# A change to a kernel

A Trainium2 kernel in Tile. Each change is traced through the code before it is run; then its result is given, and at the end why.

## The inputs

From the reference program:

~~~python
D_MODEL = 1024
BATCH = 1
SEQ = 256
DEPTH = 2
GRID_W = 64
CTX_LEN = 256
D_FF = 2816
N_MOD = 9
N_BRANCH = 3
FOURIER_GROUPS = 4
FOURIER_CH = 64
RET_HEADS = 6
RET_QK = 32
RET_V = 64
RET_CHUNK = 128
DIFF_HEADS = 6
DIFF_QK = 32
DIFF_V = 64
Q_BLOCK = 128
ROPE_BASE = 10000.0
EPS = 1e-6
F_W = FOURIER_GROUPS * FOURIER_CH
RET_QW = RET_HEADS * RET_QK
RET_VW = RET_HEADS * RET_V
DIFF_QW = DIFF_HEADS * 2 * DIFF_QK
DIFF_VW = DIFF_HEADS * DIFF_V
D_IN = F_W + 2 * RET_QW + 2 * RET_VW + 2 * DIFF_QW + DIFF_VW + N_BRANCH * D_MODEL
kernel_name = "hybrid_fourier_retention_diffattn_dit"
_drawn_inputs = setup_inputs
def setup_inputs(seed: int = 0) -> dict:
    key = jax.random.key(seed)
    ks = jax.random.split(key, 20)
    f32 = jnp.float32
    def nrm(k, shape, scale):
        return jax.random.normal(k, shape, f32) * scale
    base_logit = jnp.log(2.0 ** (5.0 + jnp.arange(RET_HEADS, dtype=f32)) - 1.0)
    return {
        "x": nrm(ks[0], (BATCH, SEQ, D_MODEL), 1.0),
        "c": nrm(ks[1], (BATCH, D_MODEL), 1.0),
        "ctx": nrm(ks[2], (BATCH, CTX_LEN, D_MODEL), 1.0),
        "c_ctx": nrm(ks[3], (D_MODEL,), 1.0),
        "w_ada": nrm(ks[4], (DEPTH, D_MODEL, N_MOD * D_MODEL), 0.5 * D_MODEL ** -0.5),
        "b_ada": nrm(ks[5], (DEPTH, N_MOD * D_MODEL), 0.02),
        "norm_g": 1.0 + nrm(ks[6], (DEPTH, 3, D_MODEL), 0.02),
        "ffn_w1": nrm(ks[7], (DEPTH, 2, D_MODEL, D_FF), D_MODEL ** -0.5),
        "ffn_w3": nrm(ks[8], (DEPTH, 2, D_MODEL, D_FF), D_MODEL ** -0.5),
        "ffn_w2": nrm(ks[9], (DEPTH, 2, D_FF, D_MODEL), D_FF ** -0.5),
        "w_in": nrm(ks[10], (DEPTH, D_MODEL, D_IN), D_MODEL ** -0.5),
        "ret_decay_logit": base_logit + nrm(ks[11], (DEPTH, 2, RET_HEADS), 0.01),
        "diff_lambda": nrm(ks[12], (DEPTH, 4, DIFF_QK), 0.1),
        "diff_subln": 1.0 + nrm(ks[13], (DEPTH, DIFF_V), 0.02),
        "w_branch_f": nrm(ks[14], (DEPTH, F_W, D_MODEL), F_W ** -0.5),
        "w_branch_r": nrm(ks[15], (DEPTH, RET_VW, D_MODEL), RET_VW ** -0.5),
        "w_branch_d": nrm(ks[16], (DEPTH, DIFF_VW, D_MODEL), DIFF_VW ** -0.5),
        "w_out": nrm(ks[17], (DEPTH, D_MODEL, D_MODEL), D_MODEL ** -0.5),
        "final_g": 1.0 + nrm(ks[18], (D_MODEL,), 0.02),
    }
def setup_inputs(seed=0):
    import zlib
    import numpy as np
    out = dict(_drawn_inputs(seed))
    spreads = {}
    factors = {'norm_g': 5.538, 'diff_subln': 26.972, 'final_g': 8.547}
    for name, (base, spread) in spreads.items():
        noise = np.random.default_rng([zlib.crc32(name.encode()), seed]).standard_normal(out[name].shape)
        drawn = base * np.exp(spread * noise) if base else spread * noise
        out[name] = jnp.asarray(drawn.astype(out[name].dtype))
    for name, factor in factors.items():
        out[name] = (out[name] * factor).astype(out[name].dtype)
    return out
~~~

## The kernel

This version passes the check below. Parts that the changes do not touch are left out, as marked.

~~~python
import math
from contextlib import ExitStack
from itertools import zip_longest
import numpy as np
import concourse.bass as bass
import concourse.tile as tile
from concourse import mybir
from concourse._compat import with_exitstack
F32 = mybir.dt.float32
F32R = mybir.dt.float32r
AF = mybir.ActivationFunctionType
ALU = mybir.AluOpType
AX = mybir.AxisListType
P = 128
D = 1024
KD = D // P
L = 256
NTOK = 2 * L
DEPTH = 2
DFF = 2816
KF = DFF // P
NMOD = 9
GRID_W = 64
HEADS = 6
QK = 32
DV = 64
EPS = 1e-6
SCALE = QK ** -0.5
O_F, O_RQ, O_RK, O_RV, O_RG, O_DQ, O_DK, O_DV, O_GT = 0, 256, 448, 640, 1024, 1408, 1792, 2176, 2560
def _constants():
# ... lines 31 to 33 left out
    def swap(half):
        m = np.zeros((P, P), f32)
        for p in range(P):
            m[p ^ half, p] = 1.0
        return m
    out["k_perm"] = np.stack([swap(16), swap(8)], 1)
    def inv(dim):
        return (10000.0 ** (-(np.arange(0, dim, 2, dtype=f32) / f32(dim)).astype(np.float64))).astype(f32)
    t = np.arange(L)
    p = np.arange(P)
# ... lines 44 to 64 left out
    out["k_dftl"] = np.ascontiguousarray(cl.reshape(2, P, 2, L).transpose(1, 0, 2, 3)).astype(f32)
    return out
@with_exitstack
def dit_kernel(ctx: ExitStack, tc: tile.TileContext, I: dict, out: bass.AP):
    nc = tc.nc
    v, s, te, gp, sy = nc.vector, nc.scalar, nc.tensor, nc.gpsimd, nc.sync
    const = ctx.enter_context(tc.tile_pool(name="const", bufs=1))
    xp = ctx.enter_context(tc.tile_pool(name="xp", bufs=1))
    hp = ctx.enter_context(tc.tile_pool(name="hp", bufs=1))
    wr = ctx.enter_context(tc.tile_pool(name="wr", bufs=4))
    wh = ctx.enter_context(tc.tile_pool(name="wh", bufs=4))
    sm = ctx.enter_context(tc.tile_pool(name="sm", bufs=2))
    ps = ctx.enter_context(tc.tile_pool(name="ps", bufs=2, space=bass.MemoryType.PSUM))
    def psum(name):
        return ps.tile([P, 2, 512], F32, tag="ps", name=name)
    def psum_bg(name):
        return ps.tile([P, 2, 512], F32, tag="psf", name=name)
    def cload(name, shape):
        t = const.tile(shape, F32, name=name)
        sy.dma_start(t, I[name])
        return t
    ident = cload("k_ident", [P, P])
    rows = sm.tile([72, P], F32, tag="brow", name="rows", bufs=1)
    sy.dma_start(rows[0:8], I["c"].rearrange("b (k p) -> (b k) p", p=P))
    sy.dma_start(rows[8:16], I["c_ctx"].rearrange("(k p) -> k p", p=P))
    sy.dma_start(rows[16:64], I["norm_g"].rearrange("l n (k p) -> (l n k) p", p=P))
    sy.dma_start(rows[64:72], I["final_g"].rearrange("(k p) -> k p", p=P))
    ones = const.tile([P, P], F32, name="ones")
    v.memset(ones, 1.0 / D)
    bones = const.tile([P, P], F32, name="bones")
    v.memset(bones, 0.0)
    for i in range(2):
        v.memset(bones[DV * i:DV * (i + 1), DV * i:DV * (i + 1)], 1.0 / DV)
    ones32 = const.tile([P, 32], F32, name="ones32")
    v.memset(ones32, 1.0)
    eps = const.tile([P, 1], F32, name="eps")
    v.memset(eps, EPS)
    X = [xp.tile([P, KD, NTOK], F32, tag="x", name="xT")]
    dram = ctx.enter_context(tc.tile_pool(name="dram", bufs=1, space=bass.MemoryType.DRAM))
    colT = const.tile([P, 72], F32, name="colT")
    pt = psum("pt_rows")
    te.transpose(pt[:, 0, 0:72], rows[0:72, :], ident[0:72, 0:72])
    v.tensor_copy(colT, pt[:, 0, 0:72])
    cs = const.tile([P, KD, 2], F32, name="cs")
    s.activation(cs, colT[:, 0:16].rearrange("p (t k) -> p k t", t=2), AF.Silu)
    ng = colT[:, 16:64].rearrange("p (l n k) -> p l n k", l=2, n=3)
    fg = colT[:, 64:72]
    modT, biasT = [], []
    for l in range(DEPTH):
        modT.append(const.tile([P, NMOD, KD, 2], F32, name=f"modT{l}"))
        biasT.append(const.tile([P, NMOD * KD], F32, name=f"biasT{l}"))
    amod = [const.tile([P, 3, KD, 2], F32, name=f"amod{l}") for l in range(DEPTH)]
    gmod = [const.tile([P, 2, KD, 2], F32, name=f"gmod{l}") for l in range(DEPTH)]
    def load_bias(l):
        br = sm.tile([72, P], F32, tag="brow", name=f"brow{l}", bufs=1)
        sy.dma_start(br, I["b_ada"][l].rearrange("(k p) -> k p", p=P))
        pb = psum_bg(f"pb{l}")
        te.transpose(pb[:, 0, 0:72], br, ident[0:72, 0:72])
        v.tensor_copy(biasT[l], pb[:, 0, 0:72])
    def modulated(l, m):
        if m % 3 == 1:
            n = m // 3
            v.scalar_tensor_tensor(amod[l][:, n], modT[l][:, m], 1.0, ng[:, l, n].unsqueeze(2).to_broadcast([P, KD, 2]),
                                   op0=ALU.add, op1=ALU.mult)
        if m in (2, 8):
            v.tensor_scalar_mul(gmod[l][:, m // 8], modT[l][:, m], 0.5)
    def ada_first(l, hf, pool, c32):
        pa = psum_bg(f"pa{l}")
        for k in range(KD):
            w = wr.tile([P, 2, 512], F32, tag="wr", name="wada")
            sy.dma_start(w, I["w_ada"][l, k * P:(k + 1) * P, 0:2 * D]
                         .rearrange("p (m h c) -> p m h c", m=2, h=2)[:, :, hf])
            for m in range(2):
                te.matmul(pa[32 * m:32 * m + 32, 0, :], c32[:, k, :], w[:, m], start=(k == 0), stop=(k == KD - 1),
                          tile_position=(0, 32 * m))
            yield
        mrow = pool.tile([64, 512], F32, tag="mrow", name="mrow")
        v.tensor_copy(mrow, pa[0:64, 0, :])
# ... lines 143 to 149 left out
        v.scalar_tensor_tensor(amod[l][:, 0, k4], modT[l][:, 1, k4], 1.0,
                               ng[:, l, 0, k4].unsqueeze(2).to_broadcast([P, 4, 2]), op0=ALU.add, op1=ALU.mult)
        yield
    def ada(l, m, pool):
        acc = pool.tile([P, 2, D], F32, tag="aacc", name="aacc")
        for k in range(KD):
            w = wr.tile([P, D], F32, tag="wr", name="wada")
            sy.dma_start(w, I["w_ada"][l, k * P:(k + 1) * P, m * D:(m + 1) * D])
            for t in range(2):
                if k == 0:
                    v.tensor_scalar_mul(acc[:, t], w, cs[:, k, t:t + 1])
                else:
                    v.scalar_tensor_tensor(acc[:, t], w, cs[:, k, t:t + 1], acc[:, t], op0=ALU.mult, op1=ALU.add)
            yield
        pa = psum_bg(f"pa{l}_{m}")
        for q in range(4):
            te.matmul(pa[32 * q:32 * q + 32, 0, :], ones32, acc[:, q % 2, (q // 2) * 512:(q // 2 + 1) * 512],
                      start=True, stop=True, tile_position=(0, 32 * q))
        mrow = pool.tile([P, 512], F32, tag="mrow", name="mrow")
# ... lines 169 to 175 left out
        modulated(l, m)
        yield
    pending = []
    def background(n):
        while n > 0 and pending:
            try:
                next(pending[0])
                n -= 1
            except StopIteration:
                pending.pop(0)
    def weave(main, fill, share):
        due = 0.0
        live = True
        for _ in main:
            due += share
            while live and due >= 1:
                due -= 1
                live = next(fill, "end") != "end"
        for _ in fill:
            pass
    def split(srcs, nk, n, own=None):
        pool, tag = own or (wh, "w")
        raw = wr.tile([P, nk, n], F32, tag="wr", name="wraw")
        o = 0
        for src in srcs:
            wd = src.shape[-1]
            sy.dma_start(raw[:, :, o:o + wd], src)
            o += wd
        if tag == "v":
            hi, lo = (pool.tile([P, 3, NTOK], F32R, tag=f"v{i}", name=x).rearrange("p a b -> p (a b)")[:, 0:nk * n]
                      .rearrange("p (k n) -> p k n", k=nk) for i, x in enumerate(("whi", "wlo")))
        else:
            hi = pool.tile([P, nk, n], F32R, tag=tag + "hi", name="whi")
            lo = pool.tile([P, nk, n], F32R, tag=tag + "lo", name="wlo")
        split_act(hi, lo, raw)
        return hi, lo
    def rowsof(w, k0, nk, c0, n):
        return w[k0 * P:(k0 + nk) * P, c0:c0 + n].rearrange("(k p) n -> p k n", p=P)
    def mm3(o, wt, k, c0, x, start, stop):
        hi, lo = wt
        xh, xl = x
        a, b = hi[:, k, c0:c0 + P], lo[:, k, c0:c0 + P]
        te.matmul(o, a, xh, start=start, stop=False)
        te.matmul(o, a, xl, start=False, stop=False)
        te.matmul(o, b, xh, start=False, stop=stop)
    def split_act(hi, lo, src):
        s.copy(hi, src)
        v.tensor_tensor(lo, src, hi.bitcast(F32), ALU.subtract)
    def rsqrt(y, t, ms):
        s.activation(y, ms, AF.Abs_reciprocal_sqrt, bias=eps)
        v.tensor_tensor(t, y, y, ALU.mult)
        v.scalar_tensor_tensor(t, ms, EPS, t, op0=ALU.add, op1=ALU.mult)
        v.tensor_scalar(t, t, -0.5, 1.5, op0=ALU.mult, op1=ALU.add)
        v.tensor_tensor(y, y, t, ALU.mult)
    class Stats:
        def __init__(self, name):
            self.name, self.n = name, [0, 0]
            self.acc = sm.tile([P, NTOK], F32, tag="acc", name=f"acc_{name}", bufs=1)
            self.rstd = sm.tile([P, NTOK], F32, tag="rstd", name=f"rstd_{name}", bufs=1)
        def add(self, k, t):
# ... lines 236 to 238 left out
            else:
                sq = sm.tile([P, L], F32, tag="sq", name="sq")
# ... lines 241 to 243 left out
            if self.n[t] == KD:
                ms = psum(f"ms_{self.name}{t}")[:, 0, 0:L]
                te.matmul(ms, ones, self.acc[:, c], start=True, stop=True)
                tmp = sm.tile([P, L], F32, tag="sq", name="rtmp")
                rsqrt(self.rstd[:, c], tmp, ms)
    def norm_mod(st, l, n, nt, hhi, hlo, ks=range(KD)):
        for t in range(nt // L):
            c = slice(t * L, (t + 1) * L)
            for k in ks:
                h = sm.tile([P, L], F32, tag="h", name="h")
                v.tensor_tensor(h, X[0][:, k, c], st.rstd[:, c], ALU.mult)
                s.activation(h, h, AF.Identity, scale=amod[l][:, n, k, t:t + 1], bias=modT[l][:, 3 * n, k, t:t + 1])
                split_act(hhi[:, k, c], hlo[:, k, c], h)
    def residual(gate, d, t, acc):
        c = slice(t * L, (t + 1) * L)
        v.scalar_tensor_tensor(X[0][:, d, c], acc[:, c], gate[:, d, t:t + 1], X[0][:, d, c],
                               op0=ALU.mult, op1=ALU.add)
    def product(acc, chunks, x, nt, apart=False, outer=False, tiles=2):
        xh, xl = x
        last = chunks[-1][1] + chunks[-1][2] - 1
        for c in ([slice(t * L, (t + 1) * L) for t in range(nt // L)] if apart else [slice(0, nt)]):
            for ms in ([(m,) for m in range(tiles)] if outer else [range(tiles)]):
                for wt, k0, n in chunks:
                    for k in range(n):
                        for m in ms:
                            mm3(acc[:, m, c], wt, k, m * P, (xh[:, k0 + k, c], xl[:, k0 + k, c]),
                                k0 + k == 0, k0 + k == last)
            yield
    def run(gen):
        for _ in gen:
            pass
    def new_h(name):
        return (hp.tile([P, KD, NTOK], F32R, tag="hhi", name=f"hhi_{name}"),
                hp.tile([P, KD, NTOK], F32R, tag="hlo", name=f"hlo_{name}"))
    def load(w, kt, c0, r0=0, pool=None, tags=()):
        return [(split([rowsof(w, r0 + k, min(4, kt - k), c0, 2 * P)], min(4, kt - k), 2 * P,
                       pool and (pool, tags[k // 4])), k, min(4, kt - k))
                for k in range(0, kt, 4)]
    def to_residual(w, kt, x, nt, gate, st, pool, tags, r0=0):
        for cg in range(4):
            acc = psum("py")
# ... lines 285 to 291 left out
            else:
                for k in range(0, kt, 4):
                    n = min(4, kt - k)
                    wt = split([rowsof(w, r0 + k, n, cg * 2 * P, 2 * P)], n, 2 * P)
                    for i in range(n):
                        for m in range(2):
                            mm3(acc[:, m, 0:nt], wt, i, m * P, (x[0][:, k + i, 0:nt], x[1][:, k + i, 0:nt]),
                                k + i == 0, k + i == kt - 1)
                    yield
                for t in range(nt // L):
                    for d in range(2):
                        residual(gate, 2 * cg + d, t, acc[:, d])
                        if st is not None:
                            st.add(2 * cg + d, t)
    def ffn(l, f, nt, st, mods, rest=None):
# ... lines 307 to 312 left out
        with tc.tile_pool(name=f"ffn{l}{f}", bufs=1) as fp:
            steps = (ada(*m, fp) for m in mods)
            pending[:] = [x for x in steps]
            total = len(mods) * (KD + 1)
            state = [0, 0]
            def tick():
                state[0] += 1
                want = min(total, -(-total * state[0] // 56))
                background(want - state[1])
                state[1] = max(want, state[1])
            for half, (g0, g1) in enumerate(((0, 6), (6, 11))):
                nk = 2 * (g1 - g0)
                ghi = fp.tile([P, 12, NTOK], F32R, tag="ghi", name="ghi")
                glo = fp.tile([P, 12, NTOK], F32R, tag="glo", name="glo")
                for g in range(g0, g1):
                    p1, p3 = psum("p1"), psum_bg("p3")
                    if g == 0 and rest is not None:
                        for k0 in (0, 4):
                            wts = [split([rowsof(w, k0, 4, 0, 2 * P)], 4, 2 * P) for w in (w1, w3)]
                            for _ in zip(rest, range(KD if k0 == 0 else 1)):
                                pass
                            norm_mod(st, l, 2 * f, nt, hhi, hlo, range(k0, k0 + 4))
# ... lines 335 to 340 left out
                    elif g == 0:
                        for _ in zip_longest(*[product(acc, c, (hhi, hlo), nt, apart=True) for acc, c in zip((p1, p3), first)]):
                            pass
                    else:
                        for acc, w in ((p1, w1), (p3, w3)):
                            run(product(acc, load(w, KD, g * 2 * P), (hhi, hlo), nt))
                            tick()
                            tick()
                    j = slice(2 * (g - g0), 2 * (g - g0) + 2)
                    gt = fp.tile([P, 2, NTOK], F32, tag="gt", name="gt")[:, :, 0:nt]
                    s.activation(gt, p1[:, :, 0:nt], AF.Silu)
                    v.tensor_tensor(gt, gt, p3[:, :, 0:nt], ALU.mult)
                    split_act(ghi[:, j, 0:nt], glo[:, j, 0:nt], gt)
                for _ in to_residual(w2, nk, (ghi, glo), nt, gmod[l][:, f], st if half else None, fp, ("a", "b", "c"), 2 * g0):
                    tick()
        return st
    mixer_consts = {}
    def load_mixer_consts():
        mixer_consts.update(perm=cload("k_perm", [P, 2, P]), rope=cload("k_rope", [P, 4, L]),
                            dist=cload("k_dist", [P, 384]))
    lgs, lams, slns = [], [], []
    def mixer_scalars(l):
        z = sm.tile([P, 12], F32, tag="z", name="z")
        sy.dma_start(z, I["ret_decay_logit"][l].rearrange("a h -> (a h)").unsqueeze(0).to_broadcast([P, 12]))
        e = sm.tile([P, 12], F32, tag="z1", name="z1")
        v.tensor_scalar_mul(e, z, -1.0)
        v.tensor_tensor(e, e, z, ALU.min)
        s.activation(e, e, AF.Exp)
        r = sm.tile([P, 12], F32, tag="z2", name="z2")
        v.tensor_scalar_add(r, e, 2.0)
        v.reciprocal(r, r)
        v.tensor_tensor(r, r, e, ALU.mult)
        r2 = sm.tile([P, 12], F32, tag="z3", name="z3")
        v.tensor_tensor(r2, r, r, ALU.mult)
        q = sm.tile([P, 12], F32, tag="z4", name="z4")
        v.memset(q, 1.0 / 17)
        for i in range(7, -1, -1):
            v.tensor_tensor(q, q, r2, ALU.mult)
            v.tensor_scalar_add(q, q, 1.0 / (2 * i + 1))
        v.tensor_tensor(q, q, r, ALU.mult)
        lg = const.tile([P, 4, 12], F32, name=f"lg{l}")
        v.tensor_scalar_min(z, z, 0.0)
        v.scalar_tensor_tensor(lg[:, 0], q, -2.0, z, op0=ALU.mult, op1=ALU.add)
        v.tensor_scalar_mul(lg[:, 1], lg[:, 0], -1.0)
        v.tensor_scalar_mul(lg[:, 2], lg[:, 0], float(L))
        lgs.append(lg)
        lv = sm.tile([P, 4, QK], F32, tag="lv", name="lv")
        sy.dma_start(lv, I["diff_lambda"][l].rearrange("a d -> (a d)").unsqueeze(0).to_broadcast([P, 4 * QK]))
        pr = sm.tile([P, 2, QK], F32, tag="lvp", name="lvp")
        v.tensor_tensor(pr, lv[:, 0:4:2], lv[:, 1:4:2], ALU.mult)
        ls = sm.tile([P, 2], F32, tag="lvs", name="lvs")
        v.reduce_sum(ls, pr, axis=AX.X)
        s.activation(ls, ls, AF.Exp)
        lam_init = 0.8 - 0.6 * math.exp(-0.3 * l)
        nlam = const.tile([P, 1], F32, name=f"nlam{l}")
        v.tensor_tensor(nlam, ls[:, 1:2], ls[:, 0:1], ALU.subtract)
        v.tensor_scalar_add(nlam, nlam, -lam_init)
        lams.append(nlam)
        sl = const.tile([P, 1], F32, name=f"subln{l}")
        for i in range(2):
            sy.dma_start(sl[64 * i:64 * i + 64], I["diff_subln"][l].unsqueeze(1))
        v.tensor_scalar_mul(sl, sl, 1.0 - lam_init)
        slns.append(sl)
    def mixer(l, nq, st):
        nt = NTOK
        nqt = nq // P
        lg, nlam, sln = lgs[l], lams[l], slns[l]
# ... lines 408 to 410 left out
        def hx(k, n):
            return hhi[:, k, 0:n], hlo[:, k, 0:n]
        later = []
        def drain():
            while later:
                later.pop(0)()
        def proj(segs, n, evac, get=psum, apart=False):
            width = sum(wd for sg in segs for _, wd in sg)
            acc = get("pj")
            runs = []
            for sg in segs:
                for c0, wd in sg:
                    if runs and runs[-1][0] + runs[-1][1] == c0:
                        runs[-1][1] += wd
                    else:
                        runs.append([c0, wd])
            def weights(c):
                return split([rowsof(win, 4 * c, 4, c0, wd) for c0, wd in runs], 4, width)
            if apart:
                chunks = [(weights(c), 4 * c, 4) for c in range(2)]
                yield
                for _ in product(acc, chunks, (hhi, hlo), n, apart=True, tiles=len(segs)):
                    yield
            else:
                for c in range(2):
                    wt = weights(c)
                    for k in range(4):
                        kk = 4 * c + k
                        for j in range(len(segs)):
                            mm3(acc[:, j, 0:n], wt, k, j * P, hx(kk, n), kk == 0, kk == KD - 1)
                    drain()
                    if c == 0:
                        yield
            for j in range(len(segs)):
                evac(j, acc[:, j, 0:n])
            yield
        with tc.tile_pool(name=f"mx{l}", bufs=1) as mp:
            br = [mp.tile([P, n, nq], F32, name=f"br{i}_{l}") for i, n in enumerate((2, 3, 3))]
            mixed = mp.tile([P, KD, nq], F32, name=f"mixed{l}")
            ml = ExitStack()
            mq = ml.enter_context(tc.tile_pool(name=f"mq{l}", bufs=1))
            mt = ml.enter_context(tc.tile_pool(name=f"mt{l}", bufs=2))
            def roped(dst, a, n, which, parts):
                rt = mt.tile([P, 2, L], F32, tag="rt", name="rt")
                raw, t1 = rt[:, 0], rt[:, 1]
                s.copy(raw, a[:, 0:L])
                if n > L:
                    for t, (p0, p1) in zip(dst, parts):
                        s.copy(t[0:p1 - p0, L:n], a[p0:p1, L:n])
                def rotate():
                    pp = psum_bg("pp")
                    te.matmul(pp[:, 0, 0:L], perm[:, which], raw, start=True, stop=True)
                    v.tensor_tensor(t1, raw, rope[:, 2 * which], ALU.mult)
                    v.tensor_tensor(raw, pp[:, 0, 0:L], rope[:, 2 * which + 1], ALU.mult)
                    for t, (p0, p1) in zip(dst, parts):
                        v.tensor_tensor(t[0:p1 - p0, 0:L], t1[p0:p1], raw[p0:p1], ALU.add)
                later.append(rotate)
            rqt = mq.tile([P, 2, NTOK], F32, tag="aT0", name="rq")
            rkt = mq.tile([P, 2, NTOK], F32, tag="aT1", name="rk")
            rq, rk = [rqt[:, 0], rqt[:, 1]], [rkt[:, 0], rkt[:, 1]]
            def rev(j, a):
                if j == 0:
                    roped([rq[0]], a, nq, 0, [(0, P)])
                else:
                    roped([rk[0]], a, nt, 0, [(0, P)])
            first = [proj([[(O_RQ, P)], [(O_RK, P)]], nt, rev, apart=True),
# ... lines 477 to 481 left out
            st = Stats(f"m{l}")
            shared = nq > L
            if shared:
                kept = dram.tile([P, KD, NTOK], F32, name="kept")
                sy.dma_start(kept, X[0])
            for _ in zip_longest(*first):
                pass
            def proj_tok(c0, dst):
                accs = [psum("pv"), psum_bg("pv")]
                for c in range(KD // 2):
# ... lines 492 to 500 left out
                    if c == 1:
                        drain()
                for j in range(4):
                    s.copy(dst[:, j], accs[j // 2][:, j % 2, 0:384])
            rv = mq.tile([P, 4, HEADS * DV], F32, tag="v0", name="rv")
            proj_tok(O_RV, rv)
            dv = mq.tile([P, 4, HEADS * DV], F32, name="dv")
            proj_tok(O_DV, dv)
            dq = [mq.tile([P, nq], F32, name=f"dq{j}") for j in range(3)]
            dk = [mq.tile([P, NTOK], F32, name=f"dk{j}") for j in range(3)]
            uT, rg = br[2][:, 0:2], mixed[:, 4:7]
            def projections():
                yield from proj([[(O_DK, P)], [(O_DK + P, P)]], nt,
                                lambda j, a: roped([dk[j]], a, nt, 1, [(0, P)]), psum_bg)
                yield from proj([[(O_F, P)], [(O_F + P, P)]], nq,
                                lambda j, a: s.copy(uT[:, j, 0:nq], a), psum_bg)
                yield from proj([[(O_RG, P)], [(O_RG + P, P)]], nq,
                                lambda j, a: s.activation(rg[:, j, 0:nq], a, AF.Silu), psum_bg)
                yield from proj([[(O_DQ, P)], [(O_DQ + P, P)]], nq,
                                lambda j, a: roped([dq[j]], a, nq, 1, [(0, P)]), psum_bg)
                yield from proj([[(O_RG + 2 * P, P)]], nq,
                                lambda j, a: s.activation(rg[:, 2, 0:nq], a, AF.Silu), psum_bg)
                yield from proj([[(O_DK + 2 * P, P)]], nt,
                                lambda j, a: roped([dk[2]], a, nt, 1, [(0, P)]), psum_bg)
                yield from proj([[(O_DQ + 2 * P, P)]], nq,
                                lambda j, a: roped([dq[2]], a, nq, 1, [(0, P)]), psum_bg)
                drain()
            def fourier():
                dftc = wr.tile([P, 2, P], F32, tag="wr", name="dftc")
                sy.dma_start(dftc, I["k_dftc"])
                dftl = wr.tile([P, 2, 2, L], F32, tag="wr", name="dftl")
                sy.dma_start(dftl, I["k_dftl"])
                fa = mixed.rearrange("p k n -> p (k n)")[:, 0:nqt * 512].rearrange("p (t a b c) -> p t a b c", t=nqt, a=2, b=2)
                for tt in range(nqt):
                    pf = psum("pf")
                    for ct in range(2):
                        te.matmul(pf[:, 0, ct * 256:(ct + 1) * 256], uT[:, ct, tt * P:(tt + 1) * P],
                                  dftc.rearrange("p a b -> p (a b)"), start=True, stop=True)
                    s.copy(fa[:, tt].rearrange("p a b c -> p (a b c)"), pf[:, 0])
                for t in range(nq // L):
                    pf = psum("pf2")
                    for ct in range(2):
                        for lt in range(2):
                            for cs in range(2):
                                te.matmul(pf[:, ct, 0:L], fa[:, 2 * t + lt, ct, cs], dftl[:, lt, cs],
                                          start=(lt == 0 and cs == 0), stop=(lt == 1 and cs == 1))
                    v.tensor_copy(br[0][:, :, t * L:(t + 1) * L], pf[:, :, 0:L])
            def readout(n, finish):
                for j in range(3):
                    o = br[n][:, j, 0:nq]
                    tmp = mt.tile([P, 2, NTOK], F32, tag="big", name="osq")
                    y, t = tmp[:, 0, 0:nq], tmp[:, 1, 0:nq]
                    s.activation(y, o, AF.Square)
                    ms = psum("po")[:, 0, 0:nq]
                    te.matmul(ms, bones, y, start=True, stop=True)
                    rsqrt(y, t, ms)
                    finish(j, o, y)
            def retention():
                for j in range(HEADS // 2):
                    masks = []
                    mask = mq.tile([P, 4, 384], F32, tag="v1", name="mask")
                    for h in (2 * j, 2 * j + 1):
                        lf, lb = slice(h, h + 1), slice(6 + h, 7 + h)
                        m1, m2 = mask[:, 2 * (h % 2)], mask[:, 2 * (h % 2) + 1]
                        m3 = mt.tile([P, 384], F32, tag="m3", name="m3", bufs=1)
                        v.tensor_scalar(m1, dist, 0.0, lg[:, 0, lf], op0=ALU.max, op1=ALU.mult)
                        v.tensor_scalar(m2, dist, 0.0, lg[:, 1, lb], op0=ALU.min, op1=ALU.mult)
                        v.tensor_tensor(m1, m1, m2, ALU.add)
                        s.activation(m1, m1, AF.Exp)
                        v.tensor_tensor(m1[:, P:2 * P], m1[:, P:2 * P], ident, ALU.add)
                        s.activation(m2, dist, AF.Exp, scale=lg[:, 0, lf], bias=lg[:, 2, lf])
                        s.activation(m3, dist, AF.Exp, scale=lg[:, 1, lb], bias=lg[:, 2, lb])
                        v.tensor_tensor(m2, m2, m3, ALU.add)
                        masks.append((m1, m2))
                    for t in range(nq // L):
                        keys = (0, 1, 2, 3) if t == 0 else (2, 3)
                        sds = []
                        for i in range(2):
                            h = 2 * j + i
                            hq, hk = (rq[0], rk[0]) if h < 4 else (rq[1], rk[1])
                            pb = slice(32 * (h % 4), 32 * (h % 4) + 32)
                            pS = psum("pS")
                            sd = mt.tile([P, 4, L], F32, tag="big", name="sd")
                            for n, jt in enumerate(keys):
                                te.matmul(pS[:, n // 2, (n % 2) * L:(n % 2 + 1) * L], hk[pb, jt * P:(jt + 1) * P],
                                          hq[pb, t * L:(t + 1) * L], start=True, stop=True)
                            for n, jt in enumerate(keys):
                                o = pS[:, n // 2, (n % 2) * L:(n % 2 + 1) * L]
                                w0 = P - P * (jt % 2)
                                mk = masks[i][0 if jt // 2 == t else 1]
                                v.scalar_tensor_tensor(sd[:, n], o, SCALE, mk[:, w0:w0 + L], op0=ALU.mult, op1=ALU.mult)
                            sds.append(sd)
                            yield
                        pO = psum("pO")
                        for n, jt in enumerate(keys):
                            for i in range(2):
                                te.matmul(pO[DV * i:DV * (i + 1), 0, 0:L], rv[:, jt, (2 * j + i) * DV:(2 * j + i + 1) * DV],
                                          sds[i][:, n], start=(n == 0), stop=(n == len(keys) - 1),
                                          tile_position=(0, DV * i))
                        v.tensor_copy(br[1][:, j, t * L:(t + 1) * L], pO[:, 0, 0:L])
                        yield
            def retention_out(j, o, y):
                v.tensor_tensor(y, y, rg[:, j, 0:nq], ALU.mult)
                v.tensor_tensor(o, o, y, ALU.mult)
            weave(retention(), projections(), 0.8 if nq > L else 1.5)
            fourier()
            readout(1, retention_out)
            def stacked(j):
                if shared:
                    both = xp.tile([P, KD, NTOK], F32R, tag="x", name="qk")
                    qs, ks = both[:, 0:4], both[:, 4:8]
                else:
                    qs = mq.tile([P, 4, nq], F32R, tag="qs", name="qs")
                    ks = mq.tile([P, 4, NTOK], F32R, tag="ks", name="ks")
                n = 0
                for src, dst, lows in ((dk[j], ks, (0, 0, 1)), (dq[j], qs, (0, 1, 0))):
                    w = dst.shape[-1]
                    part = [mt.tile([P, NTOK], F32R, tag="rt", name=f"part{i}")[:, 0:w] for i in range(2)]
                    split_act(part[0], part[1], src)
                    for hm in range(4):
                        for a in range(3):
                            o, i = dst[32 * a:32 * a + 32, hm], part[lows[a]][32 * hm:32 * hm + 32].bitcast(F32)
                            (s.copy, v.tensor_copy, gp.tensor_copy)[n % 3](o, i)
                            n += 1
                return qs, ks
            def attention():
                late = None
                for j in range(HEADS // 2):
                    if late is not None:
                        pv = late()
                        yield
                        pv()
                        late = None
                    qs, ks = stacked(j)
                    yield
                    for t in range(nq // L):
                        k0, nk = (0, 4) if t == 0 else (2, 2)
                        aT = [mq.tile([P, 4, L], F32, tag=f"aT{i}", name=f"aT{i}") for i in range(2)]
                        for it in range(2):
                            for i in range(2):
                                ts = slice(t * L + it * P, t * L + (it + 1) * P)
                                pS = psum("pD")
                                nm = mt.tile([P, 2], F32, tag="nm", name="nm")
                                sums = mt.tile([P, 2], F32, tag="sums", name="sums")
                                ex = mt.tile([P, 2, 512], F32, tag="big", name="ex")
                                for m in range(2):
                                    te.matmul(pS[:, m, 0:nk * P], qs[0:96, 2 * i + m, ts],
                                              ks[0:96, 2 * i + m, k0 * P:(k0 + nk) * P], start=True, stop=True)
                                v.reduce_max(nm, pS[:, :, 0:nk * P], axis=AX.X)
                                v.tensor_scalar_mul(nm, nm, -SCALE)
# ... lines 651 to 658 left out
                                def values(j=j, t=t, it=it, i=i, k0=k0, nk=nk, ex=ex, aT=aT):
                                    pT = psum("pT")
                                    for kt in range(nk):
                                        te.transpose(pT[:, 0, kt * P:(kt + 1) * P], ex[:, 1, kt * P:(kt + 1) * P], ident)
                                    s.copy(aT[i][:, 0:nk, it * P:(it + 1) * P],
                                           pT[:, 0, 0:nk * P].rearrange("p (k t) -> p k t", k=nk))
                                    if it == 0 or i == 0:
                                        return None
                                    def pv():
                                        for kt in range(nk):
                                            for i in range(2):
                                                h = 2 * j + i
                                                te.matmul(pT[DV * i:DV * (i + 1), 1, 0:L],
                                                          dv[:, k0 + kt, h * DV:(h + 1) * DV], aT[i][:, kt],
                                                          start=(kt == 0), stop=(kt == nk - 1),
                                                          tile_position=(0, DV * i))
                                        v.tensor_copy(br[2][:, j, t * L:(t + 1) * L], pT[:, 1, 0:L])
                                    return pv
                                if late is not None:
                                    pv = late()
                                    yield
                                    if pv is not None:
                                        pv()
                                yield
                                late = values
                pv = late()
                yield
                pv()
                yield
            def attention_out(j, o, y):
                v.scalar_tensor_tensor(o, o, sln, y, op0=ALU.mult, op1=ALU.mult)
            wb = [(I["w_branch_f"][l], 2), (I["w_branch_r"][l], 3), (I["w_branch_d"][l], 3)]
            def merged(n, get, pool):
                w, nk = wb[n]
                bh = pool.tile([P, 3, NTOK], F32R, tag="v0", name="bh")[:, 0:nk, 0:nq]
                bl = pool.tile([P, 3, NTOK], F32R, tag="v1", name="bl")[:, 0:nk, 0:nq]
                split_act(bh, bl, br[n][:, :, 0:nq])
                late = None
                for d in range(0, KD, 2):
                    acc = get("pg")
                    for c in range(2):
                        wt = split([rowsof(win, 4 * c, 4, O_GT + n * D + d * P, 256)], 4, 256)
                        for k in range(4):
                            kk = 4 * c + k
                            for m in range(2):
                                mm3(acc[:, m, 0:nq], wt, k, m * P, hx(kk, nq), kk == 0, kk == KD - 1)
                            if k == 1:
                                yield
                        if c == 0 and late is not None:
                            late()
                        yield
                    gts = [pool.tile([P, NTOK], F32, tag=f"g{m}", name="gt")[:, 0:nq] for m in range(2)]
                    for m in range(2):
                        gate(gts[m], acc[:, m, 0:nq])
                    wt = split([rowsof(w, 0, nk, d * P, 256)], nk, 256)
                    def branch(d=d, gts=gts, wt=wt):
                        acc = get("pb")
                        for m in range(2):
                            for k in range(nk):
                                mm3(acc[:, m, 0:nq], wt, k, m * P, (bh[:, k], bl[:, k]), k == 0, k == nk - 1)
                        for m in range(2):
                            o, gt = mixed[:, d + m, 0:nq], gts[m]
                            if n == 0:
                                v.tensor_tensor(o, gt, acc[:, m, 0:nq], ALU.mult)
                            else:
                                v.tensor_tensor(gt, gt, acc[:, m, 0:nq], ALU.mult)
                                v.tensor_tensor(o, o, gt, ALU.add)
                    late = branch
                late()
                yield
            def gate(o, a):
                s.activation(o, a, AF.Sigmoid)
            def fills():
                yield from merged(0, psum_bg, mq)
                yield from merged(1, psum_bg, mq)
            weave(attention(), fills(), 0.55 if nq > L else 1.0)
            readout(2, attention_out)
            ml.close()
            if shared:
                X[0] = xp.tile([P, KD, NTOK], F32, tag="x", name="xT")
                sy.dma_start(X[0], kept)
            with tc.tile_pool(name=f"mm{l}", bufs=1) as mm:
                run(merged(2, psum_bg, mm))
                mhi = mm.tile([P, KD, NTOK], F32R, name="mhi")
                mlo = mm.tile([P, KD, NTOK], F32R, name="mlo")
                for d in range(0, KD, 2):
                    split_act(mhi[:, d:d + 2, 0:nq], mlo[:, d:d + 2, 0:nq], mixed[:, d:d + 2, 0:nq])
                run(to_residual(I["w_out"][l], KD, (mhi, mlo), nq, modT[l][:, 5], st, mm, ("v", "a")))
        return st
    load_bias(0)
    st = Stats("x")
    with tc.tile_pool(name="xin", bufs=1) as xi:
        c32 = xi.tile([P, KD, 32], F32, name="c32")
        v.memset(c32, 0.0)
        v.tensor_copy(c32[:, :, 0:2], cs)
        with tc.tile_pool(name="xl", bufs=1) as xl:
            xr = [xl.tile([P, D], F32, name=f"xr{t}") for t in range(4)]
            for t in range(4):
                sy.dma_start(xr[t], I["x" if t < 2 else "ctx"][0, (t % 2) * P:(t % 2 + 1) * P, :])
            for t in range(4):
                pt = psum("px")
                for k in range(KD):
                    te.transpose(pt[:, k // 4, (k % 4) * P:(k % 4 + 1) * P], xr[t][:, k * P:(k + 1) * P], ident)
                copy = v.tensor_copy if t % 2 else s.copy
                copy(X[0][:, :, t * P:(t + 1) * P], pt.rearrange("p a (b t) -> p (a b) t", t=P))
        run(ada_first(0, 0, xi, c32))
        for t in range(2):
            for k in range(KD):
                st.add(k, t)
        st = ffn(0, 0, NTOK, st, [(0, m) for m in range(2, 8)], ada_first(0, 1, xi, c32))
    load_mixer_consts()
    for l in range(DEPTH):
        mixer_scalars(l)
    st = mixer(0, NTOK, st)
    load_bias(1)
    st = ffn(0, 1, NTOK, st, [(0, 8)] + [(1, m) for m in range(4)])
# ... lines 775 to 777 left out
    with tc.tile_pool(name="outp", bufs=2) as op:
        xg = op.tile([P, KD, L], F32, name="xg")
        for k in range(KD):
            v.scalar_tensor_tensor(xg[:, k], X[0][:, k, 0:L], fg[:, k:k + 1], st.rstd[:, 0:L], op0=ALU.mult, op1=ALU.mult)
        for t in range(2):
# ... lines 783 to 785 left out
            ot = op.tile([P, D], F32, tag="ot", name="ot")
            s.copy(ot, pt.rearrange("p a b -> p (a b)"))
            sy.dma_start(out[0, t * P:(t + 1) * P, :], ot)
_INS = ["x", "c", "ctx", "c_ctx", "w_ada", "b_ada", "norm_g", "ffn_w1", "ffn_w3", "ffn_w2", "w_in",
        "ret_decay_logit", "diff_lambda", "diff_subln", "w_branch_f", "w_branch_r", "w_branch_d", "w_out", "final_g"]
def kernel(**inputs):
# ... lines 792 to 798 left out
    for name, a in arrays.items():
        args[name] = nc.dram_tensor(name, a.shape, mybir.dt.from_np(a.dtype), kind="ExternalInput").ap()
    o = nc.dram_tensor("out", (1, L, D), F32, kind="ExternalOutput").ap()
# ... lines 802 to 806 left out
~~~

## The check

Each version is built for the chip and then run in the instruction-level simulator with its race detector on. The run must end, and the outputs must be finite and agree with the reference within bounds. A version can fail by a data race, a semaphore race, a deadlock, NaN or inf, wrong values, a read of memory that it has not written, or a refusal by the build. The simulator fills memory that was never written with NaN and refuses most reads of bytes that still belong to an earlier tile. Tile gives a tile its slot at its first write; tiles of one tag take their slots in the order in which the code first writes them, while other ready work may be reordered; a deadlock over slots is found when the kernel is built.

## Change 1, to the kernel above

~~~diff
--- before.py
+++ after.py
@@ -509,6 +509,28 @@
             dq = [mq.tile([P, nq], F32, name=f"dq{j}") for j in range(3)]
             dk = [mq.tile([P, NTOK], F32, name=f"dk{j}") for j in range(3)]
             uT, rg = br[2][:, 0:2], mixed[:, 4:7]
+            stacks = {}
+            def stacked(j):
+                ENG = (s.copy, v.tensor_copy, gp.tensor_copy)
+                if shared:
+                    both = xp.tile([P, KD, NTOK], F32R, tag="x", name="qk")
+                    qs, ks = both[:, 0:4], both[:, 4:8]
+                else:
+                    qs = mq.tile([P, 4, nq], F32R, tag="qs", name="qs", bufs=2)
+                    ks = mq.tile([P, 4, NTOK], F32R, tag="ks", name="ks", bufs=2)
+                stacks[j] = (qs, ks)
+                n = 0
+                for src, dst, lows in ((dk[j], ks, (0, 0, 1)), (dq[j], qs, (0, 1, 0))):
+                    w = dst.shape[-1]
+                    part = [mt.tile([P, NTOK], F32R, tag="rt", name=f"part{i}")[:, 0:w] for i in range(2)]
+                    split_act(part[0], part[1], src)
+                    for hm in range(4):
+                        for a in range(3):
+                            o, i = dst[32 * a:32 * a + 32, hm], part[lows[a]][32 * hm:32 * hm + 32].bitcast(F32)
+                            ENG[n % len(ENG)](o, i)
+                            n += 1
+                        if hm % 2:
+                            yield
             def projections():
                 yield from proj([[(O_DK, P)], [(O_DK + P, P)]], nt,
                                 lambda j, a: roped([dk[j]], a, nt, 1, [(0, P)]), psum_bg)
@@ -518,6 +540,7 @@
                                 lambda j, a: s.activation(rg[:, j, 0:nq], a, AF.Silu), psum_bg)
                 yield from proj([[(O_DQ, P)], [(O_DQ + P, P)]], nq,
                                 lambda j, a: roped([dq[j]], a, nq, 1, [(0, P)]), psum_bg)
+                yield from stacked(0)
                 yield from proj([[(O_RG + 2 * P, P)]], nq,
                                 lambda j, a: s.activation(rg[:, 2, 0:nq], a, AF.Silu), psum_bg)
                 yield from proj([[(O_DK + 2 * P, P)]], nt,
@@ -562,7 +585,7 @@
                     for h in (2 * j, 2 * j + 1):
                         lf, lb = slice(h, h + 1), slice(6 + h, 7 + h)
                         m1, m2 = mask[:, 2 * (h % 2)], mask[:, 2 * (h % 2) + 1]
-                        m3 = mt.tile([P, 384], F32, tag="m3", name="m3", bufs=1)
+                        m3 = mt.tile([P, NTOK], F32, tag="rt", name="m3")[:, 0:384]
                         v.tensor_scalar(m1, dist, 0.0, lg[:, 0, lf], op0=ALU.max, op1=ALU.mult)
                         v.tensor_scalar(m2, dist, 0.0, lg[:, 1, lb], op0=ALU.min, op1=ALU.mult)
                         v.tensor_tensor(m1, m1, m2, ALU.add)
@@ -605,24 +628,6 @@
             weave(retention(), projections(), 0.8 if nq > L else 1.5)
             fourier()
             readout(1, retention_out)
-            def stacked(j):
-                if shared:
-                    both = xp.tile([P, KD, NTOK], F32R, tag="x", name="qk")
-                    qs, ks = both[:, 0:4], both[:, 4:8]
-                else:
-                    qs = mq.tile([P, 4, nq], F32R, tag="qs", name="qs")
-                    ks = mq.tile([P, 4, NTOK], F32R, tag="ks", name="ks")
-                n = 0
-                for src, dst, lows in ((dk[j], ks, (0, 0, 1)), (dq[j], qs, (0, 1, 0))):
-                    w = dst.shape[-1]
-                    part = [mt.tile([P, NTOK], F32R, tag="rt", name=f"part{i}")[:, 0:w] for i in range(2)]
-                    split_act(part[0], part[1], src)
-                    for hm in range(4):
-                        for a in range(3):
-                            o, i = dst[32 * a:32 * a + 32, hm], part[lows[a]][32 * hm:32 * hm + 32].bitcast(F32)
-                            (s.copy, v.tensor_copy, gp.tensor_copy)[n % 3](o, i)
-                            n += 1
-                return qs, ks
             def attention():
                 late = None
                 for j in range(HEADS // 2):
@@ -631,8 +636,11 @@
                         yield
                         pv()
                         late = None
-                    qs, ks = stacked(j)
-                    yield
+                    if shared and j > 0:
+                        yield from stacked(j)
+                    qs, ks = stacks[j]
+                    if not shared and j < 2:
+                        yield from stacked(j + 1)
                     for t in range(nq // L):
                         k0, nk = (0, 4) if t == 0 else (2, 2)
                         aT = [mq.tile([P, 4, L], F32, tag=f"aT{i}", name=f"aT{i}") for i in range(2)]
@@ -707,7 +715,7 @@
                         if c == 0 and late is not None:
                             late()
                         yield
-                    gts = [pool.tile([P, NTOK], F32, tag=f"g{m}", name="gt")[:, 0:nq] for m in range(2)]
+                    gts = [pool.tile([P, nq], F32, tag=f"g{m}", name="gt") for m in range(2)]
                     for m in range(2):
                         gate(gts[m], acc[:, m, 0:nq])
                     wt = split([rowsof(w, 0, nk, d * P, 256)], nk, 256)
~~~

### Trace

1. The hunks, in order.
- H1: `stacked(j)` moves ahead of `projections` and becomes a generator. It records `stacks[j]`. Tags `qs` and `ks` in `mq` get `bufs=2`. It touches tag `x` in `xp` (bufs 1), tag `rt` in `mt` (bufs 2), `dk[j]` and `dq[j]`.
- H2: `yield from stacked(0)` is inserted directly after the `proj` of `O_DQ, O_DQ + P`. It reads `dk[0]` and `dq[0]` and takes two `rt` tiles for each.
- H3: `m3` moves from its own tag to tag `rt`, shape [P, 512] cut to 384 columns.
- H4: the old `stacked` is removed.
- H5: `attention` calls `stacked(j)` for j > 0 when shared, and `stacked(j + 1)` ahead of use when not shared.
- H6: `gts` takes shape [P, nq] instead of [P, NTOK] sliced.

2. Who writes `dq[0]`? In `roped`, `s.copy(raw, a[:, 0:L])` fills an `rt` tile at once, and `s.copy(t[0:p1 - p0, L:n], ...)` fills columns L:n at once when n > L. Columns 0:L are written only in `rotate`, by `v.tensor_tensor(t[0:p1 - p0, 0:L], t1[p0:p1], raw[p0:p1], ALU.add)`. That closure is deferred: `later.append(rotate)`. It is traced when `drain()` runs.

3. Where does `drain()` run? The non-apart `proj` runs weights(0), mm3s, `drain()`, yield, weights(1), mm3s, `drain()`, then `evac(j, ...)` for each j, then `yield`. No drain follows the evacs, so a proj's rotates are traced inside the next proj or at the final `drain()` of `projections`.
- proj DK: evacs queue rotates for dk[0] and dk[1].
- proj F, c = 0: `drain()` traces both. `dk[0]` is complete from here.
- proj RG: nothing queued.
- proj DQ: evacs allocate `rt` tiles A (dq[0]) and B (dq[1]), write `raw` in each, and queue two rotates. The generator yields.
- Next step of the generator: `stacked(0)`. The next `drain()` of `projections` sits in proj `O_RG + 2 * P`, after `stacked(0)` is exhausted.

4. Can another drain come in between? `weave` interleaves `retention()`, whose printed lines contain no `drain()`. The one in `proj_tok` ran before the weave. `stacked` has none. So `stacked(0)` is traced with A and B written and their readers not yet traced.

5. Slots of tag `rt`: `mt` has `bufs=2`. Sizes are `rt` [P, 2, 256] fp32 = 2048 B per partition, `part` [P, 512] = 2048 B, and new `m3` [P, 512] = 2048 B, so the slot size is unchanged. First-write order at this point for layer 0 (nq = 512, shared):
- A, slot 1, written by `s.copy(raw, ...)`.
- B, slot 2, written by `s.copy(raw, ...)`.
- part0(dk), by `s.copy(hi, src)`, needs a slot.
- part1(dk), by `v.tensor_tensor(lo, src, hi, subtract)`, needs the other slot.
- part0(dq) and part1(dq) follow.

A is released only after its `rotate`: the matmul on `raw`, two multiplies and the add into `dq[0][:, 0:L]`. B likewise after the add into `dq[1]`.

6. Does this form a cycle? `split_act(part[0], part[1], src)` with src = dq[0] is traced before rotate(A). It reads all 512 columns of `dq[0]`, and rotate(A) later writes columns 0:256. Dependencies follow trace order, so the add in rotate(A) is a write-after-read on both `s.copy(hi, dq[0])` and the subtract into `lo`.
- rotate(A)'s add waits for the writes of part0(dq) and part1(dq).
- The subtract reads `hi` and writes `lo`, so both dq parts must hold a slot at the same time.
- A holds one of the two slots until that add has finished.

Three tiles of one tag would have to be live with two slots. Reordering does not remove this, since A is first written before any part.

7. The stall comes earlier still. B has no such edge, as dq[1] is not read by `stacked(0)`, so the scheduler may pull rotate(B) ahead, given a `psf` slot for `pp`, and free slot 2. part0(dk) takes it. part1(dk) then needs a slot. A is held as in step 6. part0(dk) is held until the subtract into part1(dk) and the copies with `lows` 0 have run. Neither slot frees. The chain is part1(dk) waits on A, A waits on the dq parts, and the dq parts come after part1(dk) in first-write order. This is a slot deadlock, and such a deadlock is found at build.

8. What would happen if the slots were enough? The split of `dq[0]` would read columns 0:256 before any instruction wrote them. For layer 0 only 256:512 are written by then. For a call with nq = 256 nothing of `dq[0]` is written. That is a read of unwritten memory at run time, behind the build in order.

9. Tag `x` in shared mode. `both` needs the single `x` slot. X[0] is saved by `sy.dma_start(kept, X[0])` before the projections. The printed lines between that DMA and `stacked(0)` read `hhi`/`hlo`, not X[0]; lines 408 to 410 and 477 to 481 are left out. The slot frees once the DMA and the earlier-traced readers of X[0] finish. For j = 1, 2, `stacked(j)` runs after the score matmuls of j − 1 are traced, and `values` reads `ex`, `aT` and `dv`, not qs/ks. No cycle arises on `x`.

10. H3 on its own. `m3` is written by `s.activation(m3, dist, ...)` and read by `v.tensor_tensor(m2, m2, m3, ALU.add)` in the next line. When it is traced while two `rt` tiles await a drain, it waits for a rotate. That rotate needs a `psf` slot and its own `raw`, not `m3`. Projections use `psum_bg` while retention uses `psum`, so the rotate can proceed without retention. This adds pressure on the tag but no certain cycle of its own.

11. H5, non-shared. j = 0 uses stacks[0] and builds stacks[1]; j = 1 builds stacks[2]; j = 2 builds none. Two slots per tag hold j and j + 1. stacks[2] reuses the slot of stacks[0], whose matmul readers were all traced in j = 0. `qs, ks = stacks[j]` is set before each use, because `stacks[j] = (qs, ks)` runs on the generator's first step. The reads `qs[0:96, ...]` match the writes a = 0..2 over partitions 0:96.

12. Space. The second buffers add 4096 B (`qs`, 4 × 256 × 4) and 8192 B (`ks`, 4 × 512 × 4) in the non-shared mixer. Removing tag `m3` saves 1536 B. H6 saves 1024 B for each of `g0` and `g1` when nq = 256. The `br` and `mixed` tiles are half size in that mixer. The full total cannot be formed from the printed lines. H6 keeps the shape that its users see, [P, nq].

13. Engines. The copies rotate over ScalarE, VectorE and GpSimd with SBUF operands only, so the bar on GpSimd touching PSUM is not met. Start partitions are multiples of 32.

14. Weighing. The fault is `stacked(0)` placed before the drain of the DQ rotates. It yields two failures. The slot cycle on `rt` (steps 6 and 7) holds on every schedule and arises in the first mixer, at build. The unwritten read of `dq[0][:, 0:L]` (step 8) could only show in a run that the build allowed. A space refusal in the later mixer is possible but not shown. The forecast is a deadlock over the `rt` slots, reported when the kernel is built.

Verdict before the run: it deadlocks (chance of passing: 2 in 100).

### Result

The version deadlocked.

~~~text
DeadlockException: Deadlock detected!
Tile pO_4049 (needed by I-4050, InstMatmult from kernel.py::620) is waiting for a slot of tag 'ps' of pool 'ps' (bufs=2); all of that tag's slots are held by pS_4013, pS_4029.
Tile part1_3985 (needed by I-3987, InstTensorTensor from kernel.py::223) is waiting for a slot of tag 'rt' of pool 'mt0' (bufs=2); all of that tag's slots are held by part0_3984, rt_3965.
Tile whi_4560 (needed by I-4562, InstTensorCopy from kernel.py::222) is waiting for a slot of tag 'whi' (without tag= or offset=, a tile's tag is its name) of pool 'wh' (bufs=4); all of that tag's slots are held by whi_4337, whi_4407, whi_4490, whi_4497.
Tile wraw_4637 (needed by I-4638, InstDMACopy from kernel.py::202) is waiting for a slot of tag 'wr' of pool 'wr' (bufs=4); all of that tag's slots are held by dftc_4221, dftl_4223, wraw_4558, wraw_4630.
If the tiles on a line above must be live at the same time, raise bufs= for their tag or give some of them another tag.
  line 810, in kernel: with tile.TileContext(nc) as tc:
~~~

## Trying a fix

Steps 6 and 7 found it: `part1_3985` waits on tag `rt`, held by `part0_3984` and `rt_3965`, the `roped` tile whose `rotate` is traced only after `stacked(0)`. A repair must trace the queued rotates first, which also completes `dq[0]` as step 8 requires.

~~~diff
--- before.py
+++ after.py
@@ -541,4 +541,5 @@
                 yield from proj([[(O_DQ, P)], [(O_DQ + P, P)]], nq,
                                 lambda j, a: roped([dq[j]], a, nq, 1, [(0, P)]), psum_bg)
+                drain()
                 yield from stacked(0)
                 yield from proj([[(O_RG + 2 * P, P)]], nq,
~~~

Both rotates now precede the parts, so the two `rt` tiles can be released and `dq[0]` is whole before its split. Tiles `m3` between parts wait only for copies that need no later retention work. The main risk is space in the second mixer: two `qs` and two `ks` buffers take 24576 bytes per partition, and the printed tiles suggest only a small margin. Left-out lines could use it up, but a pass is likely. Chance of passing: 85 in 100.

The patched version passed the check.

The pass confirms that `drain()` before `stacked(0)` ends the slot cycle and completes `dq[0]`; the patched version was not run on a chip. It cures the fault. The two DQ rotations are no longer traced behind the first matmuls of the next projection. Tags and tiles stay as the change set them. The forecast's small space margin partly rested on a guess at left-out lines. H3 and H6 were not run alone.

## Why change 1 failed

The rule is in the message: tiles that live together must fit the tag's `bufs`. Dependencies follow trace order, so a reader traced before a deferred writer makes the writer wait for it, and the tile that the writer still reads keeps its slot meanwhile.

In the original kernel, `stacked` ran after the closing `drain()` of `projections`, so no rotation was still queued when its parts were written.

On a chip. The build stops while the instructions are being ordered, so no program exists and nothing reaches a chip.

The trace in hindsight. Steps 6 and 7 decided it; step 7 named the reported state, part1 of `dk` waiting on part0 and one `rt` tile. The first-write order of step 5 is incomplete: `weave` traces the two `m3` tiles of the last head pair, now on `rt`, between part1 of `dk` and the dq parts. Step 9 leaned on left-out lines for readers of `X[0]`; the patched version keeps the early use of tag `x`, which settles that doubt. It also keeps `m3` on `rt`, which bears out step 10. The unwritten read of step 8 was not run, and the patched version does not have it. The space doubt of step 12 is settled too, since the patched version fits with the same tiles as the failing one.

To carry over. When a consumer is moved earlier in a kernel that defers work through a list such as `later`, find the `drain()` that traces its producer and check that it still comes before the new call. Then count the tiles of the shared tag that are held by undrained work against that tag's `bufs`.
